# A change to a kernel

A Trainium2 kernel in raw Bass. Each change is traced through the code before it is run; then its result is given, and at the end why.

## The inputs

From the reference program:

~~~python
D_MODEL = 1024
BATCH = 1
SEQ = 256
DEPTH = 2
D_MIX = D_MODEL
D_ATTN = D_MIX // 2
D_CONV = D_MIX - D_ATTN
N_HEADS = 4
QK_NOPE = 128
QK_ROPE = 64
V_HEAD = D_ATTN // N_HEADS
Q_LORA = 256
KV_LORA = 128
CONV_WIDTH = 3
D_IN = Q_LORA + KV_LORA + QK_ROPE + 3 * D_CONV
ROPE_BASE = 10000.0
Q_BLOCK = 128
D_FF = 2816
N_EXPERTS = 8
TOP_K = 2
D_FF_EXPERT = 3584
N_DENSE = (DEPTH + 1) // 2
N_MOE = DEPTH // 2
RMS_EPS = 1e-6
LN_EPS = 1e-5
DEEPNORM_ALPHA = (2 * DEPTH) ** 0.25
DEEPNORM_BETA = (8 * DEPTH) ** -0.25
ADA_INIT_SCALE = 0.1
kernel_name = "hybrid_mla_shortconv_moe_deepnorm_adaln"
_drawn_inputs = setup_inputs
def setup_inputs(seed: int = 0) -> dict:
    key = jax.random.key(seed)
    ks = iter(jax.random.split(key, 32))
    nrm = lambda shape, std: jax.random.normal(next(ks), shape, jnp.float32) * std
    gain = lambda shape: 1.0 + nrm(shape, 0.01)
    L = DEPTH
    x = nrm((BATCH, SEQ, D_MODEL), 1.0)
    c = nrm((BATCH, D_MODEL), 1.0)
    positions = (jnp.arange(SEQ, dtype=jnp.int32)[None, :]
                 + jax.random.randint(next(ks), (BATCH, 1), 0, 1024, dtype=jnp.int32))
    b_ada = nrm((L, 6, D_MODEL), 0.01)
    b_ada = b_ada.at[:, 2].add(1.0).at[:, 5].add(1.0).reshape(L, 6 * D_MODEL)
    return {
        "x": x,
        "c": c,
        "positions": positions,
        "w_in": nrm((L, D_MODEL, D_IN), D_MODEL ** -0.5),
        "q_norm_g": gain((L, Q_LORA)),
        "kv_norm_g": gain((L, KV_LORA)),
        "w_uq": nrm((L, Q_LORA, N_HEADS * (QK_NOPE + QK_ROPE)), Q_LORA ** -0.5),
        "w_ukv": nrm((L, KV_LORA, N_HEADS * (QK_NOPE + V_HEAD)), KV_LORA ** -0.5),
        "conv_w": nrm((L, CONV_WIDTH, D_CONV), CONV_WIDTH ** -0.5),
        "mix_norm_g": gain((L, D_MIX)),
        "w_o": nrm((L, D_MIX, D_MODEL), D_MIX ** -0.5 * DEEPNORM_BETA),
        "w_ada": nrm((L, D_MODEL, 6 * D_MODEL), D_MODEL ** -0.5 * ADA_INIT_SCALE),
        "b_ada": b_ada,
        "ln1_g": gain((L, D_MODEL)),
        "ln1_b": nrm((L, D_MODEL), 0.01),
        "ln2_g": gain((L, D_MODEL)),
        "ln2_b": nrm((L, D_MODEL), 0.01),
        "ffn_w_gate": nrm((N_DENSE, D_MODEL, D_FF), D_MODEL ** -0.5),
        "ffn_w_up": nrm((N_DENSE, D_MODEL, D_FF), D_MODEL ** -0.5),
        "ffn_w_down": nrm((N_DENSE, D_FF, D_MODEL), D_FF ** -0.5 * DEEPNORM_BETA),
        "moe_router_w": nrm((N_MOE, D_MODEL, N_EXPERTS), D_MODEL ** -0.5),
        "moe_router_b": nrm((N_MOE, N_EXPERTS), 0.01),
        "moe_w_gate": nrm((N_MOE, N_EXPERTS, D_MODEL, D_FF_EXPERT), D_MODEL ** -0.5),
        "moe_w_up": nrm((N_MOE, N_EXPERTS, D_MODEL, D_FF_EXPERT), D_MODEL ** -0.5),
        "moe_w_down": nrm((N_MOE, N_EXPERTS, D_FF_EXPERT, D_MODEL), D_FF_EXPERT ** -0.5 * DEEPNORM_BETA),
    }
def setup_inputs(seed=0):
    import zlib
    import numpy as np
    out = dict(_drawn_inputs(seed))
    spreads = {}
    factors = {'q_norm_g': 6.894,
     'kv_norm_g': 8.0,
     'mix_norm_g': 8.0,
     'ln1_g': 2.713,
     'ln2_g': 3.415,
     'moe_router_b': 31.567,
     'ln2_b': 2.863}
    for name, (base, spread) in spreads.items():
        noise = np.random.default_rng([zlib.crc32(name.encode()), seed]).standard_normal(out[name].shape)
        drawn = base * np.exp(spread * noise) if base else spread * noise
        out[name] = __import__('jax').numpy.asarray(drawn.astype(out[name].dtype))
    for name, factor in factors.items():
        out[name] = (out[name] * factor).astype(out[name].dtype)
    return out
~~~

## The kernel

This version passes the check below. Parts that the changes do not touch are left out, as marked.

~~~python
from contextlib import ExitStack
import numpy as np
import concourse.bass as bass
from concourse import mybir
F32 = mybir.dt.float32
F32R = mybir.dt.float32r
I32 = mybir.dt.int32
ALU = mybir.AluOpType
ACT = mybir.ActivationFunctionType
AX_X = mybir.AxisListType.X
P = 128
D = 1024
KC = D // P
T = 256
TT = T // P
L = 2
HEADS, NOPE, ROPE, VH = 4, 128, 64, 128
HALF = ROPE // 2
Q_LORA, KV_LORA = 256, 128
ZA = Q_LORA + KV_LORA + ROPE
D_CONV = 512
CC = D_CONV // P
FF = 2816
FF_STEPS = FF // 256
E = 8
FE = 3584
E_STEPS = FE // 512
# ... lines 28 to 34 left out
TWO_PI = 2.0 * np.pi
RING = 7
SLOT = 4096
RING_PAD = 224
HALF_PAD = 128
UNIT = 1024
SRING = 4
ERING = 6
# ... lines 43 to 46 left out
E_UNITS = 12 * E_STEPS
# ... lines 48 to 50 left out
SMALL = (("q_norm_g", Q_LORA // P), ("kv_norm_g", KV_LORA // P), ("mix_norm_g", KC), ("conv_w", 3 * CC),
         ("ln1_g", KC), ("ln1_b", KC), ("ln2_g", KC), ("ln2_b", KC))
PRM_AT = {name: L * sum(rows for _, rows in SMALL[:n]) for n, (name, _) in enumerate(SMALL)}
PRM = L * sum(rows for _, rows in SMALL)
# ... lines 55 to 62 stand in the diff
TURNED = ((0, 3), (0, 4), (1, 0), (1, 1), (1, 3), (1, 4))
BANK7 += [("ssq_conv", 1), ("ssq_attn", 1), ("ada", 1, 5, 0), ("ada", 1, 5, 1)]
ADA_ORDER = [("ada", l, n) for l in range(L) for n in range(2 * VECS)]
FF_ADA = [("ada", 0, 10), ("ada", 0, 11)] + [("ada", 1, n) for n in range(FF_STEPS - 2)]
FF_SUMS = (0, 3, 5, 5, 4, 4, 5, 5, 5, 4, 4)
FF_SUM_AT = {}
# ... lines 69 to 77 stand in the diff
    parts, rest = [], TWO_PI
    for bits in (8, 9, 9):
# ... lines 80 to 89 left out
def trunk(nc, a, out):
    with ExitStack() as ctx:
        def sb(name, shape, dt=F32, stack=ctx):
            return stack.enter_context(nc.sbuf_tensor(name, shape, dt))
        sems = {}
        def sem(name):
            sems[name] = ctx.enter_context(nc.semaphore(name))
            return sems[name]
        ps = ctx.enter_context(nc.psum_tensor("ps", [P, 8, 512], F32))
        sb("ring_pad", [P, RING_PAD])
        ring = ExitStack()
        raw = [sb(f"raw{k}", [P, SLOT], stack=ring) for k in range(RING)]
# ... lines 102 to 104 left out
        x_sb = sb("x_sb", [P, TT, D], stack=x_both)
# ... lines 106 to 109 left out
        h_t = sb("h_t", [P, KC, T])
# ... lines 111 to 117 left out
        ada_acc = sb("ada_acc", [P, 2, D])
# ... lines 119 to 123 left out
        ident = sb("ident", [P, P])
        sb("c_pad", [P, KC])
        ones = sb("ones", [P, P])
        causal = sb("causal", [P, P])
        before = sb("before", [P, P])
# ... lines 129 to 131 left out
        prm_rows = sb("prm_rows", [PRM, P], stack=setup)
# ... lines 133 to 159 left out
        prm = sb("prm", [P, PRM])
        c_act = sb("c_act", [P, KC])
        modc = sb("modc", [P, L, 4, KC])
# ... lines 163 to 202 left out
        late = ExitStack()
# ... lines 204 to 207 left out
        w_mix = sb("w_mix", [P, MRING, UNIT], F32R, mix)
# ... lines 209 to 216 left out
        first_rows = cq_t[0:3 * KC, 0, 0:P]
# ... lines 218 to 247 left out
        e_hi = [w_hi[:, k, :] for k in range(SRING)]
# ... lines 249 to 255 stand in the diff
        unit_hi, unit_lo, unit_used = sem("unit_hi"), sem("unit_lo"), sem("unit_used")
        prm_loaded, x_loaded, ln_loaded, rt_loaded = (sem("prm_loaded"), [sem(f"x_loaded{h}") for h in range(2)],
# ... lines 258 to 261 left out
        bank7_full, bank7_free = sem("bank7_full"), sem("bank7_free")
        c_ready, angles, trig_ready = sem("c_ready"), sem("angles"), sem("trig_ready")
        xn_ready, fold_ready = sem("xn_ready"), sem("fold_ready")
        x_ready, xt_mm, ht_ready = sem("x_ready"), sem("xt_mm"), sem("ht_ready")
        ht2_ready, h_hi_ready, h_lo_ready = sem("ht2_ready"), sem("h_hi_ready"), sem("h_lo_ready")
        za_mm = sem("za_mm")
        hx_hi_ready, hx_lo_ready = sem("hx_hi_ready"), sem("hx_lo_ready")
        mix_hi, mix_lo, mix_used = sem("mix_hi"), sem("mix_lo"), sem("mix_used")
# ... lines 270 to 303 left out
        def strip_src(l, n):
            vec, kh = n // 2, n % 2
            return a["w_ada"][l][kh * 512:(kh + 1) * 512, vec * D:(vec + 1) * D].rearrange("(c p) n -> p c n", p=P)
        def early_src(half, kh):
            src = a["w_ada"][0][kh * 512:(kh + 1) * 512, 0:2 * D].rearrange("(c p) (v n) -> p c v n", p=P, v=2)
            return src[:, :, :, half * 512:(half + 1) * 512]
        def win_src(l, lo, hi):
            return a["w_in"][l][:, lo:hi].rearrange("(c p) n -> p c n", p=P)
        loads = []
        def load_ada(l, n):
# ... lines 314 to 323 stand in the diff
            src, n = win_src(l, 0, ZA), 2 if l == 0 else 1
# ... lines 325 to 333 stand in the diff
        def load_oc(l):
            load_pe(("oc", l), [(0, SLOT, 4, a["w_o"][l][512:1024, :].rearrange("(c p) n -> p c n", p=P))],
# ... lines 336 to 339 left out
        for l in range(L):
            if l == 0:
                load_ada(0, 0)
# ... lines 343 to 354 stand in the diff
                load_oc(0)
# ... lines 356 to 369 left out
            if l == 0:
                for s in range(FF_STEPS + 1):
# ... lines 372 to 379 left out
                    if s >= 1:
                        rows = slice((s - 1) * 256, s * 256)
                        end = ff_first_unit(s) + 6 if s < FF_STEPS else FF_UNITS
                        loads.append((("dn", s - 1), [
                            (0, 2048, 2, a["ffn_w_down"][0][rows, :].rearrange("(c p) n -> p c n", p=P))],
                            (unit_used, end)))
# ... lines 386 to 392 stand in the diff
        def slot_of(name):
            return raw[place_of[name]][:, :]
        def low_of(name):
            return low[place_of[name]][:, :]
        def wait_load(eng, name):
            eng.wait_ge(slot_full[place_of[name]], full_at[name])
        def moe_slot(m):
            return (L0 + m) % RING
        def moe_full(i, m):
            k = moe_slot(m)
            nth = sum(1 for q in range(m) if moe_slot(q) == k) + 1
            return i * (16 * (E_LOADS // RING)) + (filled[k] + 16 * nth)
        e_loads = []
        for j in range(E_STEPS + 1):
            if j < E_STEPS:
# ... lines 408 to 419 stand in the diff
                return ht_ready, HT[v] + 8 + ACT_C.index(c) + 1
            return ht2_ready, HT2[v] + DVE_C.index(c) + 1
# ... lines 422 to 428 stand in the diff
            return BANK7.index(use)
        def prm_col(l, name, k=0, n=1):
            base = PRM_AT[name] + l * dict(SMALL)[name] + k
            return prm[:, base:base + n]
# ... lines 433 to 466 stand in the diff
                for q in range(len(loads[n][1])):
                    load_part(n, q)
            def expert_loads(i, e, first, store):
                for m, (kind, j) in enumerate(e_loads):
                    if store and m == RING:
                        sp.wait_ge(y_ready, 2 * i)
                        sp.dma_start(y_rows.rearrange("(e p) d -> e p d", p=P)[bass.ds(e - 1, 1), :, :].rearrange("a p d -> p (a d)"),
                                     y_out[:, :]).then_inc(rows_stored, 16)
                    if first and m < RING:
                        s, value = loads[L0 + m - RING][2]
                        sp.wait_ge(s, value)
                    else:
                        sp.wait_ge(unit_used, i * E_UNITS + (FF_UNITS + 4 * (m - RING + 1)))
                    if kind == "d":
                        src = a["moe_w_down"][0][bass.ds(e, 1), j * 512:(j + 1) * 512, :]
                        src = src.rearrange("a (c p) n -> p (a c) n", p=P)
                    else:
                        w = a["moe_w_gate"] if kind == "g" else a["moe_w_up"]
                        src = w[0][bass.ds(e, 1), :, j * 512:(j + 1) * 512].rearrange("a (c p) n -> p (a c) n", p=P)
                    k = moe_slot(m)
                    dst = raw[k][:, :].rearrange("p (c n) -> p c n", c=4 if kind == "d" else KC)
                    sp.dma_start(dst, src).then_inc(slot_full[k], 16)
# ... lines 489 to 507 left out
        def _(pool):
# ... lines 509 to 587 left out
        def _(act):
# ... lines 589 to 602 left out
            def drain_ada(l, vec, part=0, init=True):
# ... lines 604 to 608 left out
                elif (l, vec) in TURNED:
# ... lines 610 to 613 left out
                    e.then_inc(bank7_free, 1)
                else:
                    row = {0: 0, 1: 1, 3: 2, 4: 3}[vec]
                    one = vec in (1, 4)
                    act.activation(modc[:, l, row, :], ps[:, 7, 0:KC], ACT.Identity,
                                   bias=ones[:, 0:1] if one else eps[:, 2:3]).then_inc(bank7_free, 1)
# ... lines 620 to 622 left out
            def modulate(v, l, row, last, t):
# ... lines 624 to 626 left out
                for c in range(KC) if t == 0 else ACT_C:
                    act.wait_ge(xt_mm, TT * KC * v + KC * t + (c | 3) + 1)
                    act.activation(h_t[:, c, tok], ps[:, XT_BANK[v][t] + c // 4, (c % 4) * P:(c % 4 + 1) * P], ACT.Identity,
                                   scale=scale[:, c:c + 1], bias=shift[:, c:c + 1]).then_inc(ht_ready, 1)
# ... lines 631 to 633 left out
            def ln_rows(k):
                if k >= 1:
# ... lines 636 to 641 stand in the diff
                          allow_slow_non_contiguous=True).then_inc(pos_loaded, 16)
            act.wait_ge(c_turned, 1)
            act.activation(c_act[:, :], ps[:, 6, 0:KC], ACT.Silu).then_inc(c_ready, 1)
            act.wait_ge(consts, 1)
            act.activation(bias_cols[:, 0, :], ps[:, 6, KC:2 * KC], ACT.Identity, bias=eps[:, 2:3])
            act.activation(bias_cols[:, 1, :], ps[:, 6, 2 * KC:3 * KC], ACT.Identity, bias=ones[:, 0:1]).then_inc(c_ready, 1)
            for name, rows in SMALL:
                src = a[name].rearrange("l j (k p) -> (l j k) p" if name == "conv_w" else "l (k p) -> (l k) p", p=P)
# ... lines 650 to 659 stand in the diff
                else:
                    layer_std(1, 0)
                    modulate(2, 1, 0, None, 0)
                    layer_std(1, 1)
# ... lines 664 to 680 stand in the diff
                        act.wait_ge(ht2_ready, HT2[2 * l] + 4)
                    act.activation(hx_hi[b][:, :, :], h_t[:, 4 * b:4 * b + 4, :], ACT.Copy).then_inc(hx_hi_ready, 1)
                halve(0)
# ... lines 684 to 700 stand in the diff
                    act.activation(gb_t[:, 2 * t, 0:Q_LORA], ps[:, 4 + t, 0:Q_LORA], ACT.Square,
                                   accum_out=ssq[:, 0, t:t + 1])
                    act.activation(gb_t[:, 2 * t + 1, 0:KV_LORA], ps[:, 4 + t, Q_LORA:Q_LORA + KV_LORA], ACT.Square,
                                   accum_out=ssq[:, 1, t:t + 1]).then_inc(ssq_ready, 1)
# ... lines 705 to 719 stand in the diff
                               ACT.Copy).then_inc(gc_ready, 1)
                unit(9)
                unit(10)
# ... lines 723 to 726 left out
                act.activation(kr_t[:, :, :].rearrange("p a t -> p (a t)"), ps[:, 6, :], ACT.Copy).then_inc(znt_ready, 1)
# ... lines 728 to 737 left out
                act.activation(qn_t[:, :, :].rearrange("p c t -> p (c t)"), ps[:, 2:4, :].rearrange("p b n -> p (b n)"),
                               ACT.Copy).then_inc(qn_ready, 1)
# ... lines 740 to 809 left out
            def ff_hid(s):
# ... lines 811 to 813 left out
                dst = last_hi if s == FF_STEPS - 1 else hid_hi[:, :]
# ... lines 815 to 965 left out
            act.activation(spare[:, :], x_res[:, 1, :], ACT.Identity, accum_out=meanvar[:, 1, 0:1]).then_inc(sum_ready, 1)
            act.wait_ge(sum_ready, 1)
            act.activation(meanvar[:, 1, 0:1], meanvar[:, 1, 0:1], ACT.Copy, scale=-1.0 / D).then_inc(mean_ready, 1)
# ... lines 969 to 973 left out
            act.activation(std[:, 1:2], meanvar[:, 1, 1:2], ACT.Sqrt, scale=1.0 / D, bias=eps[:, 1:2]).then_inc(std_ready, 1)
        @block.vector
        def _(dve):
# ... lines 977 to 981 left out
            def ada_part(l, n, first, last):
                k, name, kh = ADA_ORDER.index(("ada", l, n)), ("ada", l, n), n % 2
# ... lines 984 to 1007 stand in the diff
            def ada(l, n):
                ada_part(l, n, 0, 4)
            def modulate_first(half):
                use, cols = bank7(("ada", 0, half, 0)), slice(4 * half, 4 * half + 4)
                dve.wait_ge(c_ready, 2)
                dve.wait_ge(bank7_full, use + 1)
# ... lines 1014 to 1022 stand in the diff
                tok = slice(t * P, (t + 1) * P)
                for c in DVE_C:
                    dve.wait_ge(xt_mm, TT * KC * v + KC * t + (c | 3) + 1)
                    dve.tensor_scalar(h_t[:, c, tok], ps[:, XT_BANK[v][t] + c // 4, (c % 4) * P:(c % 4 + 1) * P],
                                      scale[:, c:c + 1], shift[:, c:c + 1], ALU.mult, ALU.add).then_inc(ht2_ready, 1)
            def fold(v):
                l, row, name = v // 2, 2 * (v % 2), ("ln1", "ln2")[(v - 1) % 2]
                vec = (1, 4)[v % 2]
                dve.wait_ge(bank7_free, bank7(("ada", l, vec, ada_parts(l, vec) - 1)) + 1)
# ... lines 1032 to 1034 left out
                dve.tensor_tensor(modf[:, v, 0, :], modf[:, v, 0, :], modc[:, l, row, :], ALU.add).then_inc(fold_ready, 1)
# ... lines 1036 to 1054 left out
            def residual(k, t):
                dst = x_res[:, t, :] if k == 2 else x_sb[:, t, :]
# ... lines 1057 to 1089 left out
            def mixer(l, behind):
                if l == 0:
                    modulate_first(0)
                def unit(n):
# ... lines 1094 to 1106 stand in the diff
                        ada_part(l, v, c, c + 1)
                halve(0)
# ... lines 1109 to 1123 stand in the diff
                    dve.tensor_scalar(zn[:, t, 0:Q_LORA], ps[:, 4 + t, 0:Q_LORA], rrms[:, 0, t:t + 1], None, ALU.mult)
                    dve.tensor_scalar(zn[:, t, Q_LORA:], ps[:, 4 + t, Q_LORA:Q_LORA + KV_LORA],
# ... lines 1126 to 1128 left out
                k0 = Q_LORA + KV_LORA
                link(dve.memset(kr[:, :, :, :, :], 0.0))
# ... lines 1131 to 1142 stand in the diff
                        residual(1, n // 3 - 1)
                dve.wait_ge(mix_used, MIX_UNITS * (l + 1))
# ... lines 1145 to 1169 left out
                dve.tensor_tensor(cv[:, :, :], cv[:, :, :], gb_t[:, :, :], ALU.mult).then_inc(conv_ready, 1)
                dve.wait_ge(conv_ready, l + 1)
# ... lines 1172 to 1178 stand in the diff
                link(dve.tensor_reduce(mx[:, 0, :], p0[:, :, :], AX_X, ALU.max))
                dve.tensor_scalar(nmx[:, 0, :], mx[:, 0, :], -SCALE, None, ALU.mult).then_inc(max_ready, 1)
                sums(late, 1)
# ... lines 1182 to 1196 left out
                dve.wait_ge(bank7_free, bank7(("ssq_conv", l)) + 1)
# ... lines 1198 to 1267 left out
            sums = [(name[1], name[2], c) for name in FF_ADA for c in range(4)]
            def ff_sums(n):
                for _ in range(n):
                    l, strip, c = sums.pop(0)
# ... lines 1272 to 1407 left out
            def item(i, head, tail):
# ... lines 1409 to 1461 left out
                done = i - E + 1
# ... lines 1463 to 1572 left out
        def _(pe):
            def use_bank7(use):
                k = bank7(use)
                if k >= 1:
                    pe.wait_ge(bank7_free, k)
            def ada(l, vec, part=0):
                k = l * VECS + vec
                use_bank7(("ada", l, vec, part))
                acc = ada_acc[:, k % 2, :]
                pe.wait_ge(ada_summed, 2 * (k + 1))
                if (l, vec) in TURNED:
                    for c in range(4):
                        at = (4 * part + c) * P
                        m = pe.transpose(ps[:, 7, c * P:(c + 1) * P], acc[:, at:at + P], ident[:, :])
                elif vec in GATES:
                    m = pe.matmul(ps[:, 7, :], ones[:, :], acc[:, part * 512:(part + 1) * 512], start=True, stop=True)
                else:
# ... lines 1590 to 1617 stand in the diff
                    pe.matmul(ps[:, bank, :], ident[:, :], gate1[:, 0:512], start=True, stop=True)
            def turn_input(v, t):
                x = yv
                pe.wait_ge(xn_ready, TT * (v - 1) + t + 1)
                for c in range(KC):
                    o = (c % 4) * P
                    pe.transpose(ps[:, XT_BANK[v][t] + c // 4, o:o + P], x[:, t, c * P:(c + 1) * P], ident[:, :]).then_inc(xt_mm, 1)
            pe.wait_ge(ident_ready, 1)
            pe.wait_ge(c_loaded, 32)
# ... lines 1627 to 1637 stand in the diff
                return pe.matmul(o, x_hi, hi, start=False, stop=last, skip_group_check=True)
            def mixer(l):
# ... lines 1640 to 1642 left out
                if l == 0:
                    pe.wait_ge(half_full[2], 16)
# ... lines 1645 to 1655 left out
                def channels(first, bank, ks=range(4)):
                    for k in ks:
# ... lines 1658 to 1664 stand in the diff
                                cols, cc = slice(n * P, (n + 1) * P), (2 * k + c) % 4
                                m = three(ps[:, bank + n // 2, (n % 2) * T:(n % 2 + 1) * T], hi[:, c, cols], lo[:, c, cols],
                                          hx_hi[k // 2][:, cc, :], hx_lo[k // 2][:, cc, :],
                                          k == 0 and n % 2 == 0 and c == 0, k == 3 and n % 2 == 1 and c == 1)
                        m.then_inc(mix_used, 1)
# ... lines 1670 to 1693 stand in the diff
                        pe.transpose(ps[:, 4, k * T + t * P:k * T + (t + 1) * P], zn[:, t, k * P:(k + 1) * P], ident[:, :])
                for t in range(TT):
                    pe.transpose(ps[:, 5, t * P:(t + 1) * P], zn[:, t, Q_LORA:], ident[:, :])
# ... lines 1697 to 1814 left out
            def ff_rows(s, what, bank):
                for k in range(2):
                    u = ff_first_unit(s) + 2 * what + k
                    pe.wait_ge(unit_lo, u + 1)
                    hi = f_hi[u % ERING].rearrange("p (c n) -> p c n", c=4)
                    at = (2 * what + k) * UNIT
                    lo = low_of(("gu", s))[:, at:at + UNIT].rearrange("p (c n) -> p c n", c=4)
# ... lines 1822 to 1938 left out
            def item(i, head, tail):
                units, steps = i * E_UNITS, i * E_STEPS
                def unit(k):
                    pe.wait_ge(unit_lo, units + (FF_UNITS + k + 1))
                    at = (k % 4) * UNIT
                    return e_hi[k % ERING], low[moe_slot(k // 4)][:, at:at + UNIT]
                def rows(j, what, bank):
                    for k in range(4):
                        if j == 0 and what == 0:
                            pe.wait_ge(xg_lo_ready, i * 4 + (k + 1))
                        hi, lo = unit(moe_first_unit(j) + 4 * what + k)
# ... lines 1950 to 2043 left out
~~~

## The check

Each version is built for the chip and then run in the instruction-level simulator with its race detector on. The run must end, and the outputs must be finite and agree with the reference within bounds. A version can fail by a data race, a semaphore race, a deadlock, NaN or inf, wrong values, a read of memory that it has not written, or a refusal by the build. The simulator fills memory that was never written with NaN and refuses most reads of bytes that still belong to an earlier tile.

## Change 1, to the kernel above

~~~diff
--- before.py
+++ after.py
@@ -55,8 +55,7 @@
 PRM_LOADS = len(SMALL)
 VECS = 6
 GATES = (2, 5)
-BANK7 = [("ada", 0, 0, 0), ("ada", 0, 1, 0), "params"]
-EARLY_PE = ((3,), (3,), (3,), (3,))
+BANK7 = [("ada", 0, 0, 0), "params", ("ada", 0, 1, 0)]
 BANK7 += [("ada", 0, 2, 0), ("ada", 0, 2, 1), ("ssq_conv", 0), ("ada", 0, 3, 0), ("ada", 0, 3, 1), ("ssq_attn", 0), ("ada", 0, 4, 0), ("ada", 0, 4, 1)]
 BANK7 += [("ada", 0, 5, 0), ("ada", 0, 5, 1), ("ada", 1, 0, 0), ("ada", 1, 0, 1), ("ada", 1, 1, 0), ("ada", 1, 1, 1)]
 BANK7 += [("ada", 1, 2, 0), ("ada", 1, 2, 1), ("ada", 1, 3, 0), ("ada", 1, 3, 1), ("ada", 1, 4, 0), ("ada", 1, 4, 1)]
@@ -69,9 +68,10 @@
 for _pair in range((FF_STEPS - 1) // 2):
     FF_SUM_AT[next(s for s in range(FF_STEPS) if sum(FF_SUMS[:s + 1]) >= 8 * (_pair + 1)) + 1] = 2 * _pair + 1
 EARLY = 4
-HALVED = 6
-EARLY_AT = (0, 1, 4, 5)
+EARLY_AT = (0, 1, 5, 6)
+HALVED = (2, 3, 4)
 MIX_UNITS = 12
+MIX_ORDER = ((0, 1, 4, 5, 2, 3, 6, 7, 8, 9, 10, 11), tuple(range(12)))
 MRING = 3
 MIX_FIRST, MIX_LATE = ((4, 5, 6), (9,)), ((7, 8, 9), (10, 11))
 def split2pi():
@@ -249,7 +249,9 @@
         e_hi += [hx_lo0[:, :, :].rearrange("p c t -> p (c t)"), e_hi5[:, :]]
         xg_hi, xg_lo, xg = h_hi[:, :, 0:P], h_lo[:, :, 0:P], h_t[:, :, 0:P]
         slot_full = [sem(f"slot_full{k}") for k in range(RING)]
-        half_full = [sem(f"half_full{k}") for k in range(HALVED)]
+        half_full = {n: sem(f"half_full{n}") for n in HALVED}
+        early_full = [[sem(f"early_full{k}_{c}") for c in range(4)] for k in range(EARLY)]
+        early_half, xt_held = sem("early_half"), sem("xt_held")
         ada_set, ada_summed = sem("ada_set"), sem("ada_summed")
         c_loaded, pos_loaded, bias_loaded = sem("c_loaded"), sem("pos_loaded"), sem("bias_loaded")
         bias_zero, ident_ready = sem("bias_zero"), sem("ident_ready")
@@ -314,10 +316,12 @@
             k = ADA_ORDER.index(("ada", l, n))
             if k < EARLY:
                 src = early_src(n // 2, n % 2)
-                loads.append((("ada", l, n), [(q * SLOT // 2, (q + 1) * SLOT // 2, 2, src[:, 2 * q:2 * q + 2]) for q in range(2)],
+                loads.append((("ada", l, n), [(q * D, (q + 1) * D, 2, src[:, q]) for q in range(4)],
                               (bank7_full, BANK7.index(("ada", 0, n // 2, 0)) + 1)))
             else:
                 loads.append((("ada", l, n), [(0, SLOT, 4, strip_src(l, n))], (ada_summed, k + 1)))
+        def mix_count(l, n):
+            return MIX_UNITS * l + MIX_ORDER[l].index(n) + 1
         def load_pe(name, parts, released):
             loads.append((name, parts, released))
         def load_wa(l):
@@ -325,9 +329,9 @@
             load_pe(("wa", l), [(h * KC * ZA // n, (h + 1) * KC * ZA // n, KC // n, src[:, KC // n * h:KC // n * (h + 1), :])
                                 for h in range(n)], (za_mm, TT * (l + 1)))
         def load_block(l, b):
-            src, n = win_src(l, ZA + b * D_CONV, ZA + (b + 1) * D_CONV), 2 if l == 0 and b == 0 else 1
+            src, n = win_src(l, ZA + b * D_CONV, ZA + (b + 1) * D_CONV), 2 if l == 0 and b < 2 else 1
             load_pe((("wb", "wc", "wu")[b], l), [(h * SLOT // n, (h + 1) * SLOT // n, KC // n, src[:, KC // n * h:KC // n * (h + 1), :])
-                                                 for h in range(n)], (mix_used, MIX_UNITS * l + 4 * (b + 1)))
+                                                 for h in range(n)], (mix_used, mix_count(l, 4 * b + 3)))
         def load_qkv(l):
             load_pe(("qkv", l), [(0, 2 * 768, 2, a["w_uq"][l].rearrange("(c p) n -> p c n", p=P)),
                                  (2 * 768, 2 * 768 + 1024, 1, a["w_ukv"][l].rearrange("(c p) n -> p c n", p=P))], (v_mm, l + 1))
@@ -343,12 +347,12 @@
                 load_ada(0, 1)
                 load_wa(0)
                 load_block(0, 0)
+                load_block(0, 1)
                 load_ada(0, 2)
                 load_ada(0, 3)
-                load_block(0, 1)
                 load_ada(0, 4)
+                load_block(0, 2)
                 load_ada(0, 5)
-                load_block(0, 2)
                 load_ada(0, 6)
                 load_qkv(0)
                 load_ada(0, 7)
@@ -386,7 +390,7 @@
         place_of, full_at = {}, {}
         filled = [0] * RING
         for n, (name, parts, _) in enumerate(loads):
-            filled[n % RING] += 16 * (2 if n in EARLY_AT else 1 if n < HALVED else len(parts))
+            filled[n % RING] += 16 * (0 if n in EARLY_AT else 1 if n in HALVED else len(parts))
             place_of[name] = n % RING
             full_at[name] = filled[n % RING]
         L0 = len(loads)
@@ -408,12 +412,13 @@
                 e_loads += [("g", j), ("u", j)]
             if j >= 1:
                 e_loads.append(("d", j - 1))
-        HT, HT2 = (0, 4, 16, 28), (0, 4, 8, 12)
+        HT, HT2 = (0, 3, 15, 27), (0, 5, 9, 13)
         XT_BANK = (None, (4, 2), (0, 2), (4, 2))
         ACT_C, DVE_C = (0, 1, 2, 3), (4, 5, 6, 7)
         def chunk_ready(v, t, c):
             if v == 0:
-                return (ht_ready if c % 4 < 2 else ht2_ready), 2 * (c // 4) + c % 2 + 1
+                return ((ht_ready, 1), (ht_ready, 2), (ht2_ready, 1), (ht2_ready, 2),
+                        (ht2_ready, 3), (ht2_ready, 4), (ht2_ready, 5), (ht_ready, 3))[c]
             if t == 0:
                 return ht_ready, HT[v] + c + 1
             if c in ACT_C:
@@ -422,7 +427,7 @@
         def first_turned(c):
             return ps[:, c // 2, (c % 2) * T:(c % 2 + 1) * T]
         def mix_weight(l, n):
-            return (("wb", "wc", "wu")[n // 4], l), (n % 4) * UNIT, MIX_UNITS * l + n
+            return (("wb", "wc", "wu")[n // 4], l), (n % 4) * UNIT, MIX_UNITS * l + MIX_ORDER[l].index(n)
         def ada_parts(l, vec):
             return 2 if vec in GATES or (l, vec) in TURNED else 1
         def bank7(use):
@@ -433,34 +438,31 @@
         block = ctx.enter_context(nc.Block())
         @block.sync
         def _(sp):
-            sp.dma_start(first_rows[0:KC, :], a["c"].rearrange("a (k p) -> (a k) p", p=P)).then_inc(c_loaded, 16)
-            sp.dma_start(first_rows[KC:3 * KC, :], a["b_ada"][0:1, 0:2 * D].rearrange("a (k p) -> (a k) p", p=P)).then_inc(c_loaded, 16)
             def load_part(n, q):
                 lo, hi, chunks, src = loads[n][1][q]
-                done = half_full[n] if n < HALVED and q == 0 else slot_full[n % RING]
                 if n in EARLY_AT:
-                    dst = raw[n % RING][:, lo:hi].rearrange("p (c v n) -> p c v n", c=chunks, v=2)
-                    for v in range(2):
-                        sp.dma_start(dst[:, :, v, :], src[:, :, v, :]).then_inc(done, 16)
-                else:
-                    dst = raw[n % RING][:, lo:hi].rearrange("p (c n) -> p c n", c=chunks)
-                    sp.dma_start(dst, src).then_inc(done, 16)
+                    sp.dma_start(raw[n % RING][:, lo:hi].rearrange("p (v n) -> p v n", v=2),
+                                 src).then_inc(early_full[EARLY_AT.index(n)][q], 16)
+                else:
+                    done = half_full[n] if n in HALVED and q == 0 else slot_full[n % RING]
+                    sp.dma_start(raw[n % RING][:, lo:hi].rearrange("p (c n) -> p c n", c=chunks), src).then_inc(done, 16)
             def load_x(half):
                 cols = slice(half * 512, (half + 1) * 512)
                 sp.dma_start(x_sb[:, :, cols], a["x"][0].rearrange("(t p) d -> p t d", p=P)[:, :, cols]).then_inc(x_loaded[half], 16)
             for n in EARLY_AT[0:2]:
-                load_part(n, 0)
-                load_part(n, 1)
+                for q in range(4):
+                    load_part(n, q)
             load_x(0)
             load_part(2, 0)
             load_part(3, 0)
             load_x(1)
+            load_part(4, 0)
             for n in EARLY_AT[2:4]:
-                load_part(n, 0)
+                for q in range(4):
+                    load_part(n, q)
+            for n in HALVED:
                 load_part(n, 1)
-            load_part(2, 1)
-            load_part(3, 1)
-            for n in range(HALVED, len(loads)):
+            for n in range(RING, len(loads)):
                 if n >= RING:
                     s, value = loads[n - RING][2]
                     sp.wait_ge(s, value)
@@ -636,6 +638,8 @@
                     act.wait_ge(x_ready, TT * k)
                 for dst, src in ((ln_g, a[f"ln{k % 2 + 1}_g"]), (ln_b, a[f"ln{k % 2 + 1}_b"])):
                     act.dma_start(dst[:, :], src[k // 2:k // 2 + 1, :].to_broadcast([P, D])).then_inc(ln_loaded, 16)
+            act.dma_start(first_rows[0:KC, :], a["c"].rearrange("a (k p) -> (a k) p", p=P)).then_inc(c_loaded, 16)
+            act.dma_start(first_rows[KC:3 * KC, :], a["b_ada"][0:1, 0:2 * D].rearrange("a (k p) -> (a k) p", p=P)).then_inc(c_loaded, 16)
             act.wait_ge(bias_zero, 1)
             act.dma_start(ada_bias[0:L * VECS, :], a["b_ada"].rearrange("l (v n) -> (l v) n", n=D)).then_inc(bias_loaded, 16)
             act.dma_start(pos_i[:, :], a["positions"][0].rearrange("(t p) -> p t", p=P),
@@ -650,10 +654,15 @@
                 act.dma_start(prm_rows[PRM_AT[name]:PRM_AT[name] + L * rows, :], src).then_inc(prm_loaded, 16)
             def modulate_first(half):
                 act.wait_ge(bank7_free, bank7(("ada", 0, half, 0)) + 1)
-                act.wait_ge(xt_mm, TT * (KC // 2) * (half + 1))
-                for c in (4 * half, 4 * half + 1):
-                    act.activation(h_t[:, c, :], first_turned(c), ACT.Identity,
+                for c in ((0, 1), (7,))[half]:
+                    if half == 0:
+                        act.wait_ge(xt_mm, TT * (c + 1))
+                    act.activation(h_t[:, c, :], first_turned(c) if half == 0 else h_t[:, c, :], ACT.Identity,
                                    scale=modc[:, 0, 1, c:c + 1], bias=modc[:, 0, 0, c:c + 1]).then_inc(ht_ready, 1)
+            def hold_second():
+                act.wait_ge(xt_mm, TT * KC)
+                act.activation(h_t[:, 4:8, :].rearrange("p c t -> p (c t)"), ps[:, 2:4, :].rearrange("p b n -> p (b n)"),
+                               ACT.Copy).then_inc(xt_held, 1)
             def mixer(l):
                 if l == 0:
                     modulate_first(0)
@@ -664,17 +673,17 @@
                     modulate(2, 1, 0, None, 1)
                 def unit(n):
                     name, at, g = mix_weight(l, n)
-                    if l == 0 and n == 0:
-                        act.wait_ge(half_full[3], 16)
-                    elif at == 0 or l == 0 and n == 2:
+                    if l == 0 and n in (0, 4):
+                        act.wait_ge(half_full[(3, 4)[n // 4]], 16)
+                    elif at == 0 or l == 0 and n in (2, 6):
                         wait_load(act, name)
-                    if n >= MRING:
+                    if g >= MIX_UNITS * l + MRING:
                         act.wait_ge(mix_used, g - MRING + 1)
-                    act.activation(w_mix[:, n % MRING, :], slot_of(name)[:, at:at + UNIT], ACT.Copy).then_inc(mix_hi, 1)
+                    act.activation(w_mix[:, g % MRING, :], slot_of(name)[:, at:at + UNIT], ACT.Copy).then_inc(mix_hi, 1)
                 def halve(b):
                     if l == 0:
-                        act.wait_ge(ht_ready, 2 * (b + 1))
-                        act.wait_ge(ht2_ready, 2 * (b + 1))
+                        act.wait_ge(ht_ready, (2, 3)[b])
+                        act.wait_ge(ht2_ready, (2, 5)[b])
                     elif b == 0:
                         act.wait_ge(ht_ready, HT[2 * l] + 12)
                     else:
@@ -684,17 +693,19 @@
                 unit(0)
                 unit(1)
                 if l == 0:
+                    unit(4)
+                    hold_second()
+                    act.wait_ge(bank7_full, bank7("params") + 1)
+                    act.activation(prm[:, :], ps[:, 7, 0:PRM], ACT.Copy).then_inc(bank7_free, 1)
                     act.wait_ge(bias_loaded, 16)
                     ada_init(2)
+                    unit(5)
                     modulate_first(1)
                 halve(1)
-                if l == 0:
-                    act.wait_ge(bank7_full, bank7("params") + 1)
-                    act.activation(prm[:, :], ps[:, 7, 0:PRM], ACT.Copy).then_inc(bank7_free, 1)
                 unit(2)
                 if l == 0:
                     unit(3)
-                    unit(4)
+                    unit(6)
                     ada_init(3)
                 for t in range(TT):
                     act.wait_ge(za_mm, TT * l + t + 1)
@@ -705,15 +716,16 @@
                 act.wait_ge(ssq_ready, TT * (l + 1))
                 act.activation(rms[:, 0, :], ssq[:, 0, :], ACT.Sqrt, scale=1.0 / Q_LORA, bias=eps[:, 0:1])
                 act.activation(rms[:, 1, :], ssq[:, 1, :], ACT.Sqrt, scale=1.0 / KV_LORA, bias=eps[:, 0:1]).then_inc(rms_ready, 1)
-                for n in range(5 if l == 0 else 3, 6):
-                    unit(n)
                 if l == 0:
                     act.wait_ge(angles, 1)
                     act.activation(trig[:, :, :, :], ang[:, :, :, :], ACT.Sin).then_inc(trig_ready, 1)
-                act.wait_ge(mix_used, MIX_UNITS * l + 4)
+                else:
+                    for n in range(3, 6):
+                        unit(n)
+                act.wait_ge(mix_used, mix_count(l, 3))
                 act.activation(gb_t[:, :, :].rearrange("p c t -> p (c t)"), ps[:, 0:2, :].rearrange("p b n -> p (b n)"),
                                ACT.Copy).then_inc(gb_ready, 1)
-                for n in range(6, 9):
+                for n in range(7 if l == 0 else 6, 9):
                     unit(n)
                 act.wait_ge(mix_used, MIX_UNITS * l + 8)
                 act.activation(gc_t[:, :, :].rearrange("p c t -> p (c t)"), ps[:, 2:4, :].rearrange("p b n -> p (b n)"),
@@ -984,24 +996,24 @@
                 w = slot_of(name).rearrange("p (c n) -> p c n", c=4)
                 acc = ada_acc[:, (k // 2) % 2, :]
                 for c in range(first, last):
-                    if c == 0:
-                        if k < EARLY:
-                            dve.wait_ge(half_full[EARLY_AT[k]], 32)
-                        else:
-                            wait_load(dve, name)
-                        if kh == 1:
-                            dve.wait_ge(ada_summed, k)
-                        elif k >= EARLY:
-                            dve.wait_ge(ada_set, k // 2 - 1)
-                    if c == 2 and k < EARLY:
+                    if k < EARLY:
+                        dve.wait_ge(early_full[k][c], 16)
+                    elif c == 0:
                         wait_load(dve, name)
-                    if k < EARLY and c in EARLY_PE[k]:
-                        continue
+                    if c == 0 and kh == 1:
+                        dve.wait_ge(ada_summed, k)
+                    elif c == 0 and k >= EARLY:
+                        dve.wait_ge(ada_set, k // 2 - 1)
+                    col = c_act[:, 4 * kh + c:4 * kh + c + 1]
                     if k < EARLY and kh == 0 and c == 0:
-                        ins = dve.tensor_scalar(acc, w[:, c, :], c_act[:, 0:1], None, ALU.mult)
+                        ins = dve.tensor_scalar(acc, w[:, c, :], col, None, ALU.mult)
+                    elif k < EARLY and kh == 1 and c == 3:
+                        dve.scalar_tensor_tensor(acc[:, 0:512], w[:, c, 0:512], col, acc[:, 0:512],
+                                                 ALU.mult, ALU.add).then_inc(early_half, 1)
+                        ins = dve.scalar_tensor_tensor(acc[:, 512:D], w[:, c, 512:D], col, acc[:, 512:D], ALU.mult, ALU.add)
                     else:
-                        ins = dve.scalar_tensor_tensor(acc, w[:, c, :], c_act[:, 4 * kh + c:4 * kh + c + 1], acc, ALU.mult, ALU.add)
-                    if c < (max(q for q in range(4) if q not in EARLY_PE[k]) if k < EARLY else 3):
+                        ins = dve.scalar_tensor_tensor(acc, w[:, c, :], col, acc, ALU.mult, ALU.add)
+                    if c < 3:
                         link(ins)
                     else:
                         ins.then_inc(ada_summed, 1)
@@ -1014,9 +1026,12 @@
                 dve.tensor_tensor(modc[:, 0, 0:2, cols], ps[:, 7, 0:KC].rearrange("p (v k) -> p v k", v=2), bias_cols[:, :, cols],
                                   ALU.add).then_inc(bank7_free, 1)
                 dve.wait_ge(bank7_free, use + 1)
-                dve.wait_ge(xt_mm, TT * (KC // 2) * (half + 1))
-                for c in (4 * half + 2, 4 * half + 3):
-                    dve.tensor_scalar(h_t[:, c, :], first_turned(c), modc[:, 0, 1, c:c + 1],
+                if half == 1:
+                    dve.wait_ge(xt_held, 1)
+                for c in ((2, 3), (4, 5, 6))[half]:
+                    if half == 0:
+                        dve.wait_ge(xt_mm, TT * (c + 1))
+                    dve.tensor_scalar(h_t[:, c, :], first_turned(c) if half == 0 else h_t[:, c, :], modc[:, 0, 1, c:c + 1],
                                       modc[:, 0, 0, c:c + 1], ALU.mult, ALU.add).then_inc(ht2_ready, 1)
             def modulate(v, l, row, last, t):
                 shift, scale = modf[:, v, 0, :], modf[:, v, 1, :]
@@ -1094,13 +1109,15 @@
                     name, at, g = mix_weight(l, n)
                     dve.wait_ge(mix_hi, g + 1)
                     dve.tensor_tensor(low_of(name)[:, at:at + UNIT], slot_of(name)[:, at:at + UNIT],
-                                      w_mix[:, n % MRING, :].bitcast(F32), ALU.subtract).then_inc(mix_lo, 1)
+                                      w_mix[:, g % MRING, :].bitcast(F32), ALU.subtract).then_inc(mix_lo, 1)
                 def halve(b):
                     dve.wait_ge(hx_hi_ready, 2 * l + b + 1)
                     dve.tensor_tensor(hx_lo[b][:, :, :], h_t[:, 4 * b:4 * b + 4, :], hx_hi[b][:, :, :].bitcast(F32),
                                       ALU.subtract).then_inc(hx_lo_ready, 1)
                 first = [(n, c) for n in MIX_FIRST[l] for c in range(4)]
                 late = [(n, c) for n in MIX_LATE[l] for c in range(4)]
+                if l == 0:
+                    first = late = first + late
                 def sums(todo, n):
                     for _ in range(n):
                         v, c = todo.pop(0)
@@ -1109,15 +1126,21 @@
                 unit(0)
                 unit(1)
                 if l == 0:
-                    ada(0, 2)
+                    ada_part(0, 2, 0, 1)
+                    unit(4)
+                    ada_part(0, 2, 1, 3)
+                    unit(5)
+                    ada_part(0, 2, 3, 4)
                     ada(0, 3)
                     modulate_first(1)
                 halve(1)
                 unit(2)
                 unit(3)
-                unit(4)
                 if l == 0:
                     angle_table()
+                    unit(6)
+                else:
+                    unit(4)
                 dve.wait_ge(rms_ready, l + 1)
                 link(dve.reciprocal(rrms[:, :, :], rms[:, :, :]))
                 for t in range(TT):
@@ -1131,12 +1154,12 @@
                 link(rotate(kr[:, :, 0, 0, 0:HALF], kr[:, :, 0, 0, HALF:], ps[:, 4:6, k0:k0 + HALF],
                             ps[:, 4:6, k0 + HALF:k0 + ROPE], trig[:, 0], trig[:, 1], [rp_k[:, k] for k in range(4)]))
                 dve.tensor_copy(kr[:, :, 1, 1, :], kr[:, :, 0, 0, :]).then_inc(zn_ready, 1)
-                for n in range(5, MIX_UNITS):
-                    if n == 9:
+                for n in range(7 if l == 0 else 5, MIX_UNITS):
+                    if l == 1 and n == 9:
                         sums(first, 1)
                     unit(n)
                     if l == 0:
-                        sums(first, (0, 2, 1, 2, 2, 2, 2)[n - 5])
+                        sums(first, (1, 2, 1, 1, 6)[n - 7])
                     elif n >= 9:
                         sums(first, 1)
                     elif n in (5, 8):
@@ -1172,7 +1195,7 @@
                 for c in range(CC):
                     ins = dve.tensor_scalar(cv_t[:, c, :], cv[:, c, :], prm_col(l, "mix_norm_g", 4 + c), None, ALU.mult)
                 ins.then_inc(conv_scaled, 1)
-                sums(late, 1)
+                sums(late, 2 if l == 0 else 1)
                 dve.wait_ge(score_mm, TT * l + 1)
                 mask = causal[:, :].rearrange("p (a s) -> p a s", a=1).to_broadcast([P, HEADS, P])
                 link(dve.tensor_tensor(p0[:, :, :], ps[:, 2, :].rearrange("p (h s) -> p h s", h=HEADS), mask, ALU.add))
@@ -1590,28 +1613,27 @@
                     for c in range(KC):
                         m = pe.matmul(ps[:, 7, c:c + 1], acc[:, c * P:(c + 1) * P], ones[:, 0:1], start=True, stop=True)
                 m.then_inc(bank7_full, 1)
-            def early_rows(n, first):
-                wait_load(pe, ("ada", 0, n))
-                for q in EARLY_PE[n]:
-                    w = slot_of(("ada", 0, n))[:, q * D:(q + 1) * D]
-                    for c in range(KC):
-                        pe.matmul(ps[:, 7, c:c + 1], w[:, c * P:(c + 1) * P], c_act[:, 4 * (n % 2) + q:4 * (n % 2) + q + 1],
-                                  start=(first and q == EARLY_PE[n][0] and c == 0), stop=False, skip_group_check=True)
-            def early_sums(half):
-                pe.wait_ge(ada_summed, 2 * (half + 1))
-                for c in range(KC):
-                    m = pe.matmul(ps[:, 7, c:c + 1], ada_acc[:, half, c * P:(c + 1) * P], ones[:, 0:1],
-                                  start=False, stop=True, skip_group_check=True)
-                m.then_inc(bank7_full, 1)
+            def early_sums(half, v):
+                if v == 0:
+                    pe.wait_ge(early_half, half + 1)
+                else:
+                    pe.wait_ge(ada_summed, 2 * (half + 1))
+                for c in range(4 * v, 4 * v + 4):
+                    m = pe.matmul(ps[:, 7, c:c + 1], ada_acc[:, half, c * P:(c + 1) * P], ones[:, 0:1], start=True, stop=True)
+                if v == 1:
+                    m.then_inc(bank7_full, 1)
             def turn_first(half):
                 pe.wait_ge(x_loaded[half], 16)
                 for c in range(4 * half, 4 * half + 4):
                     for t in range(TT):
                         pe.transpose(first_turned(c)[:, t * P:(t + 1) * P], x_sb[:, t, c * P:(c + 1) * P],
                                      ident[:, :]).then_inc(xt_mm, 1)
-            def unread(n, strip):
+            def unread(n, strip, chunk):
+                pe.wait_ge(early_full[strip][chunk], 16)
                 for _ in range(n):
-                    pe.matmul(ps[:, 6, :], ident[:, :], slot_of(("ada", 0, strip))[:, 0:512], start=True, stop=True)
+                    pe.matmul(ps[:, 6, :], ident[:, :], slot_of(("ada", 0, strip))[:, chunk * D:chunk * D + 512], start=True, stop=True)
+            def unread_x():
+                pe.matmul(ps[:, 6, :], ident[:, :], x_sb[:, 0, 0:512], start=True, stop=True)
             def warm(n, bank, l):
                 pe.wait_ge(bank7_free, bank7(("ada", l, 2, 0)) + 1)
                 for _ in range(n):
@@ -1627,11 +1649,14 @@
             pe.transpose(ps[:, 6, 0:3 * KC], first_rows, ident[0:3 * KC, 0:3 * KC]).then_inc(c_turned, 1)
             pe.wait_ge(consts, 1)
             pe.wait_ge(c_ready, 2)
-            early_rows(0, True)
-            unread(3, 0)
-            early_rows(1, False)
+            unread(3, 0, 0)
+            unread(2, 1, 0)
+            unread(1, 1, 2)
+            unread(1, 1, 3)
+            early_sums(0, 0)
             turn_first(0)
-            early_sums(0)
+            early_sums(0, 1)
+            unread_x()
             def three(o, x_hi, x_lo, hi, lo, first, last):
                 pe.matmul(o, x_lo, hi, start=first, stop=False, skip_group_check=True)
                 pe.matmul(o, x_hi, lo, start=False, stop=False, skip_group_check=True)
@@ -1658,7 +1683,7 @@
                         name, at, g = mix_weight(l, first + k)
                         pe.wait_ge(hx_lo_ready, 2 * l + k // 2 + 1)
                         pe.wait_ge(mix_lo, g + 1)
-                        hi = w_mix[:, (first + k) % MRING, :].rearrange("p (c n) -> p c n", c=2)
+                        hi = w_mix[:, g % MRING, :].rearrange("p (c n) -> p c n", c=2)
                         lo = low_of(name)[:, at:at + UNIT].rearrange("p (c n) -> p c n", c=2)
                         for n in range(CC):
                             for c in range(2):
@@ -1670,24 +1695,27 @@
                 if l == 0:
                     for t in range(TT):
                         compressed(t, 0, KC // 2)
+                    turn_first(1)
+                    use_bank7("params")
+                    pe.wait_ge(prm_loaded, 16 * PRM_LOADS)
+                    pe.transpose(ps[:, 7, 0:PRM], prm_rows[:, :], ident[0:PRM, 0:PRM]).then_inc(bank7_full, 1)
                     channels(0, 0, (0, 1))
+                    pe.wait_ge(xt_held, 1)
+                    channels(4, 2, (0, 1))
                     use_bank7(("ada", 0, 1, 0))
-                    early_rows(2, True)
-                    early_rows(3, False)
-                    turn_first(1)
-                    early_sums(1)
+                    early_sums(1, 0)
+                    early_sums(1, 1)
+                    unread_x()
                     wait_load(pe, ("wa", 0))
                     for t in range(TT):
                         compressed(t, KC // 2, KC).then_inc(za_mm, 1)
-                    use_bank7("params")
-                    pe.wait_ge(prm_loaded, 16 * PRM_LOADS)
-                    pe.transpose(ps[:, 7, 0:PRM], prm_rows[:, :], ident[0:PRM, 0:PRM]).then_inc(bank7_full, 1)
                     channels(0, 0, (2, 3))
+                    channels(4, 2, (2, 3))
                 else:
                     for t in range(TT):
                         compressed(t, 0, KC).then_inc(za_mm, 1)
                     channels(0, 0)
-                channels(4, 2)
+                    channels(4, 2)
                 pe.wait_ge(zn_ready, l + 1)
                 for k in range(2):
                     for t in range(TT):
~~~

### Trace

1. Hunks in order.
 - BANK7: "params" moves to index 1 and ("ada",0,1,0) to 2. EARLY_PE goes.
 - Constants: EARLY_AT=(0,1,5,6), HALVED=(2,3,4), MIX_ORDER added.
 - Semaphores: a half_full dict, 16 `early_full`, `early_half`, `xt_held`.
 - Loads: early strips in four parts; "wc" halved and moved to place 4; "wu" to load 8. Releases use mix_count; `filled` adds 0 for early loads.
 - HT/HT2 and chunk_ready, mix_weight's g.
 - SP prologue; the c and bias-row DMAs move to ACT.
 - ACT: modulate_first, hold_second, unit order, params earlier.
 - DVE: ada_part, modulate_first, unit order, merged sums list.
 - PE: early_sums, unread, unread_x, new mixer order.

2. Load numbers. The list becomes ada0=0, ada1=1, wa=2, wb=3, wc=4, ada2=5, ada3=6, ada4=7, wu=8, ada5=9, ada6=10, qkv=11, ada7=12. This matches EARLY_AT and HALVED. The prologue issues loads 0 and 1 (four parts each), part 0 of 2, 3 and 4, loads 5 and 6, then part 1 of 2, 3 and 4. Every part is issued once, and the loop resumes at 7.

3. Shapes. `src[:, q]` is [p, v, 512] and the target is `raw[...][:, q*D:(q+1)*D]` viewed as `p (v n)`, v=2. Columns 0:512 are shift, 512:1024 scale. early_sums writes PSUM columns 0..3 and 4..7, and DVE reads them as `(v k)`, v=2. The layouts agree.

4. Counts. Early places get 0 in `filled` and increment only early_full, so load 7 is full at slot_full[0]=16. wb: part 0 gives half_full[3]=16 and part 1 gives slot_full[3]=16, where `filled` is 16. Units 0 and 4 wait on half_full 3 and 4; units 2 and 6 use wait_load. Columns 0:2048 hold units 0,1 or 4,5, so units 1 and 5 are covered.

5. Slot reuse. Load 7 enters slot 0 and load 8 slot 1 after bank7_full>=1. The readers there are DVE's sums and PE's `unread`. PE issues every unread before `early_sums(0, 1)`, which waits `ada_summed` 2; the Trainium skill's TensorE page says matmuls start and complete in program order. Load 10 waits mix_count(0,3)=6 and load 11 waits mix_count(0,7)=8: exactly the last units of wb and wc.

6. early_half. At kh=1, c=3 DVE writes acc[0:512] and increments, then writes acc[512:D]. Both read chunk 2's result, which went through `link`. PE reads only columns 0:512 after early_half, and 512: after ada_summed. The bytes are disjoint.

7. Bank 7. Use 0: full 1 by PE, free 1 by DVE. Params: PE waits free 1, ACT waits full 2 and makes free 2. Use 2: PE waits free 2, DVE waits full 3 and makes free 3. Increments by two engines are separated by PE's waits, so no threshold can be met by the wrong one.

8. Does ACT read bank 0 at xt_mm>=2 while PE still transposes chunk 1 into it? ACT first waits bank7_free 1, which follows `early_sums(0, 1)`, issued after all of turn_first(0). Those transposes are complete. DVE has the same cover through bank7_full 1.

9. hold_second copies banks 2,3 to h_t[4:8] after xt_mm 16, an fp32 Copy on ACT, legal from PSUM. PE's `channels(4, 2, (0, 1))` overwrites those banks only after `xt_held` 1. DVE waits xt_held before chunks 4..6. ACT rewrites chunk 7 with no wait on xt_held: a read after write on one engine? ACT waits bank7_free 3; DVE raised that after bank7_full 3; PE raised that after its own xt_held wait. The chain orders it.

10. Banks 0,1 are overwritten by channels(0,...) after hx_lo_ready 1, which follows halve(0), hence all four modulations. In channels, start clears bits only in its own bank (0..3), and bank 6 and 7 traffic between does not touch them.

11. Modulation counts: ACT gives chunks 0,1,7 = 3, DVE 2,3,4,5,6 = 5. chunk_ready matches. HT=(0,3,15,27) steps by 8+4 and HT2=(0,5,9,13) by 4. halve waits (2,2) then (3,5).

12. Mix order. ACT runs 0,1,4,5,2,3,6,7,8,9,10; DVE 0,1,4,5,2,3,6,7..11; PE 0,1 | 4,5 | 2,3 | 6,7. All agree with g. Ring waits: unit 5 (g3) needs mix_used 1, unit 2 (g4) 2, unit 3 (g5) 3, unit 6 (g6) 4, unit 7 (g7) 5. Layer 1 has g=12+n and 12%3=0, so slots are unchanged.

13. Cycle hunt. DVE unit(5) needs ACT unit(5), after hold_second, params, ada_init(2) and mix_used 1. PE reaches these with turn_first(1), params (free 1 already given, prm DMAs issued before the mixer) and channels(0,...), whose mix_lo 1,2 exist. Then PE needs mix_lo 4, i.e. DVE unit(5). That closes. early_sums(1) needs DVE ada(0,3), ahead of modulate_first(1). ACT's unit 2 needs only mix_used 2. DVE unit(6) precedes rms_ready, and ACT issued unit(6) before that. PE's unit 7 comes before its zn_ready wait, while DVE does unit 7 after giving zn_ready; ACT unit 7 needs mix_used 6, from units 2,3. No cycle.

14. Sums, layer 0. Before: 0+2+1+2+2+2+2 = 11 plus one at n==9 = 12, then late 1. After: 1+2+1+1+6 = 11, then 2 from the joined list. Both are 13 there, and the joined 24 entries fit the unseen remainder of 11. No empty pop.

15. Strip 5 now finishes in the n=11 trip, after unit(11). Could PE wait for ada_summed 6 before the wu units? Then ACT's unit 11 would lack mix_used 9 and DVE would stop. The place of PE's ada(0,2) call is left out; nothing printed puts it first. Likewise the storage of `low[4]`, now written earlier by unit 4, is left out.

16. unread_x writes bank 6 after c_ready 2 had closed ACT's reads there; x_sb columns 0:512 were awaited by x_loaded[0]. In the mixer, kr's use of bank 6 comes later. c DMAs from ACT still make c_loaded 32. Semaphores grow by 15; the total cannot be formed.

17. Weighing. The riskiest new access is the in-place rewrite of h_t chunk 7 beside the reuse of banks 2,3. `pe.wait_ge(xt_held, 1)` closes both, through bank7_full 3 and bank7_free 3. The remaining doubt is the postponed strip 5 sums, a possible deadlock in unprinted lines. The forecast is a pass.

Verdict before the run: it passes the check (chance of passing: 77 in 100).

### Result

The version passed the check. It also gave the right result on a Trainium2 chip.

## Why change 1 passed

A near version failed with a data race:

~~~text
RaceCondition: Single-core race (core 0)
WRITE(raw1) without proper synchronization with prior op READ(raw1) which is PE instruction #25, but this WRITE is only synchronized with PE instructions through #24. The current op is SDMA packets on HWDGE queue of SP (qSPDynamicHW) engines 0,1,2,3,4,5,6,7,8,9,10,11,12,13,14,15 (#25 on engine 0).
Prior Instruction I-5545 :  PE Matmult wait:S[early_full1_3]>=16 out=[dt.float32@ps_set+3072:[[4096, 128], [1, 512]]] in=[dt.float32@raw1_set+3072:[[4096, 128], [1, 512]], dt.float32@ident_set:[[128, 128], [1, 128]]] start_tensor_calc=True stop_tensor_calc=True tile_size=(128, 128) tile_position=(0, 0) 
[cut]
~~~

From that version to this one:

~~~diff
--- before.py
+++ after.py
@@ -1633,4 +1633,6 @@
                 for _ in range(n):
                     pe.matmul(ps[:, 6, :], ident[:, :], slot_of(("ada", 0, strip))[:, chunk * D:chunk * D + 512], start=True, stop=True)
+            def unread_x():
+                pe.matmul(ps[:, 6, :], ident[:, :], x_sb[:, 0, 0:512], start=True, stop=True)
             def warm(n, bank, l):
                 pe.wait_ge(bank7_free, bank7(("ada", l, 2, 0)) + 1)
@@ -1655,5 +1657,5 @@
             turn_first(0)
             early_sums(0, 1)
-            unread(1, 1, 3)
+            unread_x()
             def three(o, x_hi, x_lo, hi, lo, first, last):
                 pe.matmul(o, x_lo, hi, start=first, stop=False, skip_group_check=True)
@@ -1704,5 +1706,5 @@
                     early_sums(1, 0)
                     early_sums(1, 1)
-                    unread(1, 3, 3)
+                    unread_x()
                     wait_load(pe, ("wa", 0))
                     for t in range(TT):
~~~

The easiest place to break is a filler matmul issued after the signal that frees its source. Load 8 refills `raw[1]` once `bank7_full` reaches 1, as `load_ada` sets for strip 1, and `early_sums(0, 1)` gives that count.

In the near version `unread(1, 1, 3)` came after `early_sums(0, 1)`. Its matmul read `raw1_set+3072`, which is chunk 3 of strip 1, into `ps_set+3072`, bank 6. The message says the SP write was ordered with PE only through #24 while this read was #25. Its own wait on `early_full1_3` orders it after the old load, and nothing orders the new load after it.

Here `unread_x()` stands in that place and reads `x_sb[:, 0, 0:512]`, which `turn_first(0)` had awaited through `x_loaded[0]`. Every remaining `unread` of strips 0 and 1 precedes `early_sums(0, 1)`. The skill states that matmuls start and complete in program order, so count 1 covers them.

The twin, `unread(1, 3, 3)` after `early_sums(1, 1)`, read `raw[6]`, whose load 13 waits for `bank7_full` 3. Before load 13 SP has also waited for `za_mm` 2, at load 9, and PE raises that after this read, so this read was covered; it alone was not run.

The rule, a PE read must precede a PE increment that SP has waited for, directly or through a chain of waits, before it refills the slot, comes from the code's release values and the message.

The trace in hindsight. The forecast was right. Step 5 decided it: it recounts the release of slots 0 and 1 at `bank7_full` 1 and sets every `unread` before `early_sums(0, 1)`, exactly what the near version lacked. Step 17 ranked another access, the `h_t` chunk 7 rewrite, as riskiest.

Step 13 is false in "ACT's unit 2 needs only mix_used 2". Its ring wait is 2, but `wait_load(act, name)` also applies at n=2, and `halve(1)` before it waits for `ht_ready` 3 and `ht2_ready` 5. No cycle follows.

Step 15 rested on left-out lines, the place of PE's strip-5 use and the storage of `low[4]`; the pass settles both for the simulator, and the chip run gave the right result.

To carry over. When filler matmuls that read a load buffer are added or moved, check that each is issued before a PE increment that SP has waited for, directly or through a chain of waits, when it issues the buffer's next load, or that it reads memory not being refilled.
